# A change to a kernel

A Trainium2 kernel in raw Bass. Each change is traced through the code before it is run; then its result is given, and at the end why.

## The inputs

From the reference program:

~~~python
D_MODEL = 1024
BATCH = 1
SEQ = 512
DEPTH = 2
CHUNK = 64
SB_HEADS = 4
SB_HEAD_DIM = 64
SB_BLOCK = 128
GDN_HEADS = 4
GDN_HEAD_DIM = 128
GDN_CONV = 4
SC_WIDTH = 256
SC_CONV = 3
D_FF = 2816
PLE_DIM = 256
LN_EPS = 1e-5
NORM_EPS = 1e-6
ALPHA = (2 * DEPTH) ** 0.25
BETA = (8 * DEPTH) ** -0.25
SB_WIDTH = SB_HEADS * SB_HEAD_DIM
GDN_WIDTH = GDN_HEADS * GDN_HEAD_DIM
MIX_WIDTH = SB_WIDTH + GDN_WIDTH + SC_WIDTH
OFF_SB = 3 * SB_WIDTH
OFF_GDN_QKV = OFF_SB + 3 * GDN_WIDTH
OFF_GDN_Z = OFF_GDN_QKV + GDN_WIDTH
OFF_GDN_A = OFF_GDN_Z + GDN_HEADS
OFF_GDN_B = OFF_GDN_A + GDN_HEADS
IN_COLS = OFF_GDN_B + 3 * SC_WIDTH
HEAD_DIM = 128
N_MEM_TOK = 256
MEM_HEADS = 4
MEM_W = MEM_HEADS * HEAD_DIM
A_GROUPS = ((128, 1), (512, 4), (2048, 16))
N_A_GROUPS = len(A_GROUPS)
A_HEADS = 8
A_W = A_HEADS * HEAD_DIM
B_Q_HEADS = 8
B_KV_HEADS = 2
B_GROUP = B_Q_HEADS // B_KV_HEADS
B_W = B_Q_HEADS * HEAD_DIM
B_KV_W = B_KV_HEADS * HEAD_DIM
MIX_W = A_W
BRANCH_W = MIX_W + MEM_W
def setup_inputs(seed=0):
    out = dict(first_inputs(seed))
    for name, value in second_inputs(seed + 1).items():
        if name != "x":
            out[name + "_2"] = value
    return out
def setup_inputs(seed=0):
    import zlib
    import numpy as np
    out = dict(_drawn_inputs(seed))
    spreads = {}
    factors = {'gdn_norm_w': 8.0,
     'ple_b_gate': 8.0,
     'norm_g_2': 8.0,
     'mem_norm_g_2': 8.0,
     'mem_qn_g_2': 8.0,
     'mem_kn_g_2': 8.0,
     'qn_a_2': 8.0,
     'kn_a_2': 8.0,
     'qn_b_2': 8.0,
     'kn_b_2': 8.0}
    for name, (base, spread) in spreads.items():
        noise = np.random.default_rng([zlib.crc32(name.encode()), seed]).standard_normal(out[name].shape)
        drawn = base * np.exp(spread * noise) if base else spread * noise
        out[name] = __import__('jax').numpy.asarray(drawn.astype(out[name].dtype))
    for name, factor in factors.items():
        out[name] = (out[name] * factor).astype(out[name].dtype)
    return out
~~~

## The kernel

This version passes the check below. Parts that the changes do not touch are left out, as marked.

~~~python
from collections import namedtuple
from contextlib import ExitStack, contextmanager
import numpy as np
import concourse.bass as bass
from concourse import mybir
P = 128
S = 512
D = 1024
DC = D // P
DEPTH = 2
FF = 2816
FFC = FF // P
# ... lines 13 to 21 left out
N_MEM = 256
# ... lines 23 to 50 left out
M_ONES, M_IDENT, M_UPPER, M_SUFFIX, M_DIAG, M_CAUSAL, M_LEVEL = range(7)
# ... lines 52 to 56 left out
class Link:
    def __init__(self, eng, sem):
        self.eng, self.sem, self.n = eng, sem, 0
# ... lines 60 to 64 left out
    def loop(self, first, count, step):
        with self.eng.Fori(first, first + count) as i:
# ... lines 67 to 70 left out
            done = self.n
# ... lines 72 to 86 left out
def build(nc, T):
    g = Chip()
    with ExitStack() as ctx:
# ... lines 90 to 103 left out
        g.T, squares = place("T", (P, 7, S), F32)
        g.SQ, _ = place("square_parts", (P, 2, S), F32R, squares)
        g.vec, _ = place("vec", (P, N_VEC), F32)
        g.mat, _ = place("mat", (P, N_MAT, P), F32)
        g.small, _ = place("small", (P, 16, 16), F32)
        g.ones, _ = place("ones_r", (P, P), F32R)
# ... lines 110 to 114 left out
        def over(name, shape, dt, kib):
            t, off = place(name, shape, dt, arena + kib * 1024)
            assert off + int(np.prod(shape[1:])) * (2 if dt == BF16 else 4) <= end, name
            return t
# ... lines 119 to 142 left out
        g.QR = over("qk", (P, 2, 6, S), F32, 24)
        g.O = over("o", (P, 12, S), F32, 48)
# ... lines 145 to 157 stand in the diff
        g.G = over("gate", (P, 12, S), F32, 24)
        g.BV = over("b_v", (P, 4, 256), F32, 0)
        g.BK = over("b_k", (P, 2, S), F32, 4)
# ... lines 161 to 167 stand in the diff
            sbvt_done sbv_copied z_mm zs_done ln_done sp_done suf_done arg_done att_done sbo_done
            mixsrc_done mixhi_done mixlo_done qksq_done ss_done ssr_done qkn_done
# ... lines 170 to 172 left out
            value_mm rope_read memhi_done memlo_done qraw_done qsq_done sqhi_done sqlo_done ones_done qss_mm qrs_done qk_done vcopy_done
# ... lines 174 to 178 left out
        block.sync(lambda sp: sync_program(nc, sp, g, T))
        block.gpsimd(lambda pool: pool_program(nc, pool, g, T))
        block.scalar(lambda act: act_program(nc, act, g, T))
        block.vector(lambda dve: dve_program(nc, dve, g, T))
        block.tensor(lambda pe: pe_program(nc, pe, g, T))
# ... lines 184 to 190 stand in the diff
def memory_rest(i, groups):
    u0, r0 = BASE["AB"][i], R_MEM[i]
    ops = [Sum(r0, N_MEM), Sum(r0 + 1, N_MEM)]
    for t in range(2, 4):
        ops += [Unit("mem_k", u0 + 4 + t, t, r0 + t, None), Sum(r0 + t, N_MEM)]
# ... lines 196 to 206 left out
    for half in range(2):
# ... lines 208 to 308 left out
SUMS = DC - 1
# ... lines 310 to 325 left out
def summed(n, j, half=0):
    return SUM_AT[n] + j + 1 + (half if j in late(n) else 0)
def squared(n, j, half=0):
# ... lines 329 to 366 left out
def sync_program(nc, sp, g, T):
    s = g.s
    w = T["weights"]
    def load(k, u, wait):
        src = w[u, :, :]
        if wait is not None:
            sp.wait_ge(s.lo_ready, wait)
        sp.dma_start(g.raw[:, k, :], src).then_inc(g.raw_landed[k], 16)
    for u in range(RING):
        load(u, u, None)
        if u == 0:
# ... lines 378 to 383 stand in the diff
            sp.wait_ge(s.lo_ready, i * RING + (k - RING + 1))
            sp.dma_start(g.raw[:, k, :], src).then_inc(g.raw_landed[k], 16)
    for u in range(N_UNITS // RING * RING, N_UNITS):
        load(u % RING, u, u - RING + 1)
    for j in range(DC):
        sp.wait_ge(s.y_done, Y_TAIL + 8 + j + 1)
        sp.dma_start(T["out"][:, j, :], g.Y[:, j, :]).then_inc(s.out_landed, 16)
    sp.wait_ge(s.out_landed, 16 * DC)
def pool_program(nc, pool, g, T):
    s = g.s
    def low(k, ready):
        pool.wait_ge(s.hi_ready, ready)
        for part in (slice(0, UNIT // 2), slice(UNIT // 2, UNIT)):
            ins = pool.tensor_tensor(g.wl[:, k, part], g.raw[:, k, part], g.wh[:, k, part], ALU.subtract)
        ins.then_inc(s.lo_ready, 1)
# ... lines 399 to 410 left out
    def square_low(r, width):
        cols = square_cols(r, width)
        pool.wait_ge(s.sqhi_done, parts(r))
        pool.tensor_tensor(g.SQ[:, 0, cols], g.T[:, 0, cols], g.SQ[:, 1, cols], ALU.subtract).then_inc(s.sqlo_done, 1)
# ... lines 415 to 435 left out
def act_program(nc, act, g, T):
    s, ps, flat = g.s, g.ps, g.flat
    link = Link(act, s.act_link)
    fn = nc.scalar.activation
    eps_ffn, eps_ln, eps_rms, one = (g.small[:, 15, k:k + 1] for k in range(4))
    def vec(name, k, n=1):
        return g.vec[:, VEC[name][0] + k:VEC[name][0] + k + n]
    def log_exp_tables():
        act.preload_act_table_set("natural_log_exp_and_others")
    def hi(u0, i=0):
# ... lines 446 to 449 left out
        if u0 >= RING:
            act.wait_ge(s.unit_done, i * RING + (u0 - RING + 1))
        fn(g.wh[:, k, :], g.raw[:, k, :], ACT.Copy).then_inc(s.hi_ready, 1)
# ... lines 453 to 462 left out
    def square(n, j, half=None):
        cols = slice(0, S) if half is None else HALVES[half]
# ... lines 465 to 471 left out
    def inv_sqrt(out, src, scale, eps, sem):
        link(fn(out, src, ACT.Ln, scale=scale, bias=eps))
        fn(out, out, ACT.Exp, scale=-0.5).then_inc(sem, 1)
# ... lines 475 to 478 left out
    def deviation(n, half, eps):
        act.wait_ge(s.var_done, 2 * n + half + 1)
        _, rstd = norm_bank(g, n, half)
# ... lines 482 to 484 left out
        fn(rstd, log, ACT.Exp, scale=-0.5).then_inc(s.std_done, 1)
    def x_rstd(i, part):
        total, rstd, _ = rms_bank(g, i, part)
        log = g.T[:, 5, X_PARTS[i][part]]
        act.wait_ge(s.rsum_done, rsum(i, part, DC - 1))
        link(fn(log, total, ACT.Ln, scale=1.0 / D, bias=eps_rms))
        fn(rstd, log, ACT.Exp, scale=-0.5).then_inc(s.std_done, 1)
    def norm(n, eps, units, gates=None, middle=None):
        if n == 0:
            act.wait_ge(s.const_landed, 32)
            fn(g.ones[:, :], g.mat[:, M_ONES, :], ACT.Copy).then_inc(s.ones_done, 1)
# ... lines 496 to 511 left out
        for half in range(2):
            cols = HALVES[half]
            for j in range(DC):
                z, shift = norm_slot(g, n, j), vec("ln_b", 8 * n + j)
                act.wait_ge(s.norm_done, by_half(n, half, j))
                if n == 7:
                    if j >= 5:
                        act.wait_ge(s.rsum_done, rsum(0, half, j - 5))
                    fn(rms_square(g, 0, half, j), z, ACT.Square, bias=shift).then_inc(s.rsq_done, 1)
# ... lines 521 to 544 left out
    def x_square(j):
# ... lines 546 to 549 left out
            act.wait_ge(s.rsum_done, rsum(1, 0, j - 3))
        fn(rms_square(g, 1, 0, j), g.Y[:, j, :], ACT.Square).then_inc(s.rsq_done, 1)
# ... lines 552 to 558 stand in the diff
                    fn(rows_of(g.T[:, 4 + k, :]), classes(ps[:, k, :]), ACT.Silu).then_inc(s.silu_done, 1)
                else:
                    fn(g.T[:, 4 + k, :], ps[:, k, :], ACT.Silu).then_inc(s.silu_done, 1)
# ... lines 562 to 567 stand in the diff
                act.wait_ge(s.sort_in, j + 1)
                fn(g.Y[:, j, :], g.T[:, 4 + j % 2, :], ACT.Copy).then_inc(s.sort_out, 1)
        hi_many(v0, FFC // 2)
        w0 = v0 + FFC // 2
        hi(w0 + 4)
        hi(w0 + 5)
        for j in range(4):
            square(n, j)
        for k in range(2, 8):
            hi(w0 + k + 4)
# ... lines 578 to 580 left out
        square(n, 6)
        def arena():
# ... lines 583 to 589 stand in the diff
    def mix_hi(m, k, chunk, src):
        fn(g.XH[:, chunk, :], src, ACT.Copy).then_inc(s.mixhi_done, 1)
    def mixer(m):
        u0 = BASE[f"mix{m}"]
        for v in range(29):
            if v == 28:
                act.preload_act_table(ACT.Silu)
                act.wait_ge(s.unit_done, u0 + 29)
            for t in qk_tiles(v):
                if t >= 3:
                    act.wait_ge(s.qkn_done, 8 * m + t - 2)
                fn(g.T[:, 4 + t % 3, :], g.CV[:, t, :], ACT.Square).then_inc(s.qksq_done, 1)
# ... lines 602 to 632 left out
            if v == V_SBO:
                act.wait_ge(s.sbo_done, 4 * m + 4)
                act.wait_ge(s.gb_mm, 4 * m + 1)
                for k in range(2):
                    fn(sb_out(g, k), ps[:, 6 + k, :], ACT.Copy).then_inc(s.so_done, 1)
            h = sb_head(v, 0)
            if h is not None:
                sp = g.SP[:, h % 2, :]
# ... lines 641 to 645 left out
                fn(sp, sp, ACT.Ln, bias=one).then_inc(s.ln_done, 1)
# ... lines 647 to 650 left out
            if v == V_GATES:
# ... lines 652 to 656 left out
                fn(g.small[:, 8, 0:4], vec("a_log", 4 * m, 4), ACT.Exp).then_inc(s.gates_out, 1)
            if v in (17, 19):
                act.preload_act_table(ACT.Silu)
                for t in range(0, 8) if v == 17 else range(8, 12):
                    act.wait_ge(s.proj_evac, 29 * m + V_CONV + t + 1)
                    fn(g.CV[:, t, :], g.CV[:, t, :], ACT.Silu).then_inc(s.cvs_done, 1)
                log_exp_tables()
                act.wait_ge(s.cvs_done, 12 * m + (8 if v == 17 else 12))
        def turned(j):
            if j < STEPS - NT:
                act.wait_ge(s.turn_done, m * (STEPS - NT) + j + 1)
                fn(g.DD[:, j % NT, 0:2 * P], ps[:, 5 + 2 * (j % 2), 0:2 * P], ACT.Copy).then_inc(s.dcopy_done, 1)
        for j in range(2):
            turned(j)
        for e in range(m * (STEPS - NT), (m + 1) * (STEPS - NT)):
# ... lines 672 to 676 left out
            for h in range(2):
                at = slice(64 * h, 64 * h + 64)
                fn(g.XS[at, j % 2, :, at], x[at, :, at], ACT.Copy).then_inc(s.xcopy_done, 1)
# ... lines 680 to 687 left out
            if j in (15, 18, 21, 24):
                k = j // 3 - 5
                act.wait_ge(s.proj_evac, 29 * m + V_Z + k + 1)
                fn(g.PR[:, k, :], g.PR[:, k, :], ACT.Silu).then_inc(s.z_done, 1)
        log_exp_tables()
        for n in range(NT + 2):
            if n < NT:
# ... lines 695 to 698 left out
                fn(g.VN[:, :], ps[:, 1, :], ACT.Copy).then_inc(s.vn_done, 1)
# ... lines 700 to 704 left out
            if n < NT:
                act.wait_ge(s.o_mm, 4 * m + n + 1)
                fn(o, ps[:, 2, :].rearrange("p (h q) -> p h q", h=4), ACT.Copy).then_inc(s.o_copied, 1)
                act.wait_ge(s.o_copied, 4 * m + n + 1)
                fn(g.T[:, n, :].rearrange("p (h q) -> p h q", h=4), o, ACT.Square).then_inc(s.osq_done, 1)
            if n >= 2:
                cols = slice((n - 2) * P, (n - 1) * P)
                act.wait_ge(s.mixsrc_done, 4 * m + n - 1)
                fn(g.XH[:, 2:6, cols], g.CV[:, 0:4, cols], ACT.Copy).then_inc(s.mixhi_done, 1)
# ... lines 714 to 718 left out
    def ple(l):
        n, u0 = 4 * l + 3, BASE[f"ple{l}"]
        act.wait_ge(s.ple_landed, 16 * (l + 1))
        for k in range(2):
            fn(g.PH[:, k, :], g.PT_[:, k, :], ACT.Copy).then_inc(s.ph_done, 1)
        hi(u0 + 4)
        act.preload_act_table(ACT.Sigmoid)
        for j in range(early(n)):
            if j == 4:
                hi(u0 + 9)
            act.wait_ge(s.unit_done, max(gate_unit(u0, j), u0 + PROJ_UNIT[j // 4]) + 1)
            if j == 5:
                for t in range(2):
                    fn(g.PP[:, t, :], ps[:, 6 + t, :], ACT.Copy).then_inc(s.proj_copied, 1)
            if j >= 2:
                act.wait_ge(s.y_done, y_early(n, j - 2))
            fn(g.T[:, 4 + j % 2, :], ps[:, j % 4, :], ACT.Sigmoid, bias=vec("ple_b", 8 * l + j))\
                .then_inc(s.sig_done, 1)
# ... lines 737 to 749 stand in the diff
            if half == 0:
                act.wait_ge(s.late_mm, 2 * n + j - 5)
                act.wait_ge(s.y_done, y_early(n, j - 2))
            else:
                act.wait_ge(s.unit_done, gate_unit(u0, j) + 1)
# ... lines 755 to 758 left out
        act.wait_ge(s.consts_done, 7)
        norm(n, eps_ln, [u0 + 12, u0 + 13] + ([u0 + 14, u0 + 15] if l else []), gate)
    def qk_square(r, src, width=S):
        if roped(r):
            act.wait_ge(s.rope_read, r + 1 - (R_A if r < R_MEM[1] else R_A + 8))
# ... lines 764 to 766 left out
        cols = square_cols(r, width)
# ... lines 768 to 772 left out
        fn(g.T[:, 0, cols], src, ACT.Square).then_inc(s.qsq_done, 1)
        if r not in FAST:
            act.wait_ge(s.qsq_done, r + 1)
            fn(g.SQ[:, 1, cols], g.T[:, 0, cols], ACT.Copy).then_inc(s.sqhi_done, 1)
# ... lines 777 to 782 left out
        fn(rms_of(g, r, width), log, ACT.Exp, scale=-0.5).then_inc(s.qrs_done, 1)
    flat_t = g.T[:, :, :].rearrange("p a b -> p (a b)")
    def group(op):
        e0, n, k = op
        if 1 <= k <= n:
# ... lines 788 to 792 left out
            fn(flat_t[:, 2560:2560 + width], flat[:, 6 * S:6 * S + width], ACT.Copy).then_inc(s.ptc_done, 1)
        if k < n:
# ... lines 795 to 799 left out
            if e >= 2:
                act.wait_ge(s.pt_mm, e - 1)
# ... lines 802 to 818 stand in the diff
            _, _, slots = rms_bank(g, i, part)
            for j in range(DC):
                act.wait_ge(s.rms_done, rsq(i, part, j))
                fn(g.XH[:, j, X_PARTS[i][part]], slots[j % 2], ACT.Copy).then_inc(s.xhi_done, 1)
                after(j)
        def raw_squares():
            for t in range(2):
                qk_square(R_MEM[i] + t, g.MK[:, t, :], N_MEM)
        def first_half(j):
            if j == 2:
                hi(u0 + 6)
# ... lines 830 to 852 left out
    def finish(i, t):
        if t < 12:
            act.wait_ge(s.gate_done, 12 * i + t + 1)
            fn(g.G[:, t, :], g.G[:, t, :], ACT.Silu).then_inc(s.silu_g_done, 1)
        if t == 1:
            act.wait_ge(s.o_done, N_TILES_ATT[i])
        if t >= 1:
            act.wait_ge(s.gout_done, 12 * i + t)
            fn(g.OH[:, t - 1, :], g.O[:, t - 1, :], ACT.Copy).then_inc(s.ohi_done, 1)
    def attend(i):
# ... lines 863 to 867 left out
        for op in PLANS[i]:
            if not isinstance(op, Unit):
                item(op)
            else:
# ... lines 872 to 876 left out
                if op.kind == "gate":
                    act.wait_ge(s.unit_done, op.u + 1)
                    if op.t == 0:
                        act.wait_ge(s.qk_done, (R_MEM[1], R_B + 10)[i])
                    fn(g.G[:, op.t, :], ps[:, op.t % 2, :], ACT.Copy).then_inc(s.gate_done, 1)
                    if i == 0 and op.t == GATES_BEFORE:
                        act.preload_act_table(ACT.Silu)
                        for t in range(EARLY):
                            finish(i, t)
    def tail(i):
        u0 = BASE["AB"][i] + (U_A, U_B)[i] - 12
        if i == 1:
            act.preload_act_table(ACT.Silu)
        for t in range(0 if i else EARLY, 13):
            finish(i, t)
            if t >= 6 and t % 2 == 0:
# ... lines 893 to 907 stand in the diff
    hi(0)
    act.wait_ge(s.x_landed, 16)
    for j in range(DC):
        fn(g.XH[:, j, :], g.Y[:, j, :], ACT.Copy).then_inc(s.xhi_done, 1)
    for k in range(1, RING):
        hi(k)
    act.wait_ge(s.consts_done, 3)
# ... lines 915 to 923 left out
def dve_program(nc, dve, g, T):
    s, ps, flat = g.s, g.ps, g.flat
    link = Link(dve, s.dve_link)
    v = nc.vector
    ones, ident, upper = g.mat[:, M_ONES, :], g.mat[:, M_IDENT, :], g.mat[:, M_UPPER, :]
    def vec(name, k, n=1):
        return g.vec[:, VEC[name][0] + k:VEC[name][0] + k + n]
# ... lines 931 to 938 left out
    def add_up(acc, sq, j, sem, count):
        if j == 0:
            v.tensor_copy(acc, sq).then_inc(sem, 1)
        else:
            v.tensor_tensor(acc, acc, sq, ALU.add).then_inc(sem, 1)
        dve.wait_ge(sem, count)
    def sum_y(n, j, half=None):
        cols = slice(0, S) if half is None else HALVES[half]
# ... lines 947 to 951 left out
    def sum_sq(n, j, half=None):
        cols = slice(0, S) if half is None else HALVES[half]
# ... lines 954 to 958 left out
    def norm(n, write, middle=None):
# ... lines 960 to 983 left out
        def scaled(half, j):
            _, rstd = norm_bank(g, n, half)
# ... lines 986 to 990 left out
            v.scalar_tensor_tensor(out=norm_slot(g, n, j), in0=g.Y[:, j, HALVES[half]], scalar=vec("ln_g", 8 * n + j),
                                   in1=rstd, op0=ALU.mult, op1=ALU.mult).then_inc(s.norm_done, 1)
        def low(half, j):
            if n < 7:
# ... lines 995 to 997 left out
                v.scalar_tensor_tensor(out=g.XL[:, j, cols], in0=norm_slot(g, n, j), scalar=vec("ln_b", 8 * n + j),
                                       in1=g.XH[:, j, cols], op0=ALU.add, op1=ALU.subtract).then_inc(s.xlo_done, 1)
        late_part(0)
        variance(0)
        for half in range(2):
# ... lines 1003 to 1012 left out
                if half and j == 3 and middle is not None:
                    middle()
# ... lines 1015 to 1021 stand in the diff
                dve.wait_ge(s.unit_done, i * 4 + (u0 + 2 * k + 2))
                if c == 3:
                    v.tensor_tensor(rows_of(g.T[:, 6, :]), rows_of(g.T[:, 4 + k, :]), classes(ps[:, 2 + k, :]),
# ... lines 1025 to 1028 left out
                dve.wait_ge(s.gated_done, i * 2 + (FFC * c + k + 2))
                v.tensor_copy(g.HH[:, j, :].rearrange("p a n -> p (a n)"), g.T[:, 6, :]).then_inc(s.hhi_done, 1)
                dve.wait_ge(s.hhi_done, i * 2 + (FFC * c + k + 1))
# ... lines 1032 to 1037 stand in the diff
                    dve.wait_ge(s.sort_out, j - 1)
                v.tensor_copy(rows_of(g.T[:, 4 + j % 2, :]), classes(g.Y[:, j, :])).then_inc(s.sort_in, 1)
            dve.wait_ge(s.sort_out, DC)
        def write(j, half=None):
            cols = slice(0, S) if half is None else HALVES[half]
# ... lines 1043 to 1046 left out
        for j in range(early(n)):
            if j:
                sum_sq(n, j - 1)
            if j < 6:
                dve.wait_ge(s.unit_done, v0 + FFC // 2 + (-(-FFC * (j - 3) // DC) if j >= 4 else 0))
# ... lines 1052 to 1055 left out
        def write_late(j, half):
            if half == 0:
                dve.wait_ge(s.late_mm, 2 * n + 2)
            else:
                dve.wait_ge(s.unit_done, v0 + FFC)
            write(j, half)
        norm(n, write_late)
    def mix_low(m, k, chunk, src):
        dve.wait_ge(s.mixhi_done, 8 * m + k + 1)
        v.tensor_tensor(g.XL[:, chunk, :], src, g.XH[:, chunk, :], ALU.subtract).then_inc(s.mixlo_done, 1)
    def mixer(m):
# ... lines 1067 to 1094 left out
        def decays(n):
# ... lines 1096 to 1098 left out
            v.tensor_tensor(g.small[:, 6, 4 * n:4 * n + 4], heads(ps[:, 0, :])[:, :, P - 1],
                            g.small[:, 5, 4 * n:4 * n + 4], ALU.subtract).then_inc(s.kd_in, 1)
# ... lines 1101 to 1129 left out
        def step(j):
# ... lines 1131 to 1139 left out
            else:
                bank, lev = 4 + 2 * (k % 2), j // NT
# ... lines 1142 to 1149 left out
        for w in range(29):
# ... lines 1151 to 1184 left out
            if h is not None:
                sp = g.SP[:, h % 2, :]
# ... lines 1187 to 1195 left out
            if w == V_GATES + 1:
                dve.wait_ge(s.gates_out, m + 1)
                ga, sp, gg, beta = (g.small[:, k, :] for k in (0, 2, 3, 4))
# ... lines 1199 to 1273 left out
        def write(j, half=None):
# ... lines 1275 to 1279 left out
        for j in range(early(n)):
            if j:
                sum_sq(n, j - 1)
            dve.wait_ge(s.unit_done, v0 + j + 1)
            write(j)
            sum_y(n, j)
        def write_late(j, half):
            if half == 0:
                dve.wait_ge(s.late_mm, 2 * n + j - 5)
            else:
                dve.wait_ge(s.unit_done, v0 + j + 1)
            write(j, half)
        norm(n, write_late)
    def ple(l):
        n = 4 * l + 3
        for k in range(2):
            dve.wait_ge(s.ph_done, 2 * l + k + 1)
            v.tensor_tensor(g.PL[:, k, :], g.PT_[:, k, :], g.PH[:, k, :], ALU.subtract).then_inc(s.pl_done, 1)
        def write(j, half=None):
# ... lines 1299 to 1303 left out
        for j in range(early(n)):
# ... lines 1305 to 1310 left out
            if j == 3:
                for t in range(3):
                    sum_y(n, t)
# ... lines 1314 to 1323 stand in the diff
            if j == 6 and half == 0:
                dve.wait_ge(s.y_done, y_early(n, 5))
            else:
# ... lines 1327 to 1352 stand in the diff
    def qk_gain(r):
        if r % 56 < 8:
            return vec("mem_k" if r % 56 < 4 else "mem_q", r // 56)
        if r < R_MEM[1]:
            t = (r - R_A) % 6
            return vec("kn_a" if t % 2 else "qn_a", t // 2)
        return vec("kn_b" if r < R_B + 2 else "qn_b", 0)
    def qk_rope(r, u):
        x, gain, raw = normed(g, r), qk_gain(r), ps[:, r % 2, :]
        cos, sin = g.ROPE[:, 0, :], g.ROPE[:, 1, :]
        dve.wait_ge(s.consts_done, 7)
        dve.wait_ge(s.unit_done, u + 1)
        v.scalar_tensor_tensor(out=x, in0=raw, scalar=gain, in1=cos, op0=ALU.mult, op1=ALU.mult)
# ... lines 1366 to 1376 left out
        dve.wait_ge(s.rope_read, r + 1 - (R_A if r < R_MEM[1] else R_A + 8))
# ... lines 1378 to 1380 left out
    def qk_apply(r, width):
        x, rstd = normed(g, r), rms_of(g, r, width)
        dve.wait_ge(s.qrs_done, r + 1)
        dve.wait_ge(s.consts_done, 7)
        dve.wait_ge(s.qraw_done, r + 1)
        if roped(r):
            v.tensor_tensor(x, x, rstd, ALU.mult).then_inc(s.qk_done, 1)
# ... lines 1388 to 1392 left out
        kind, hd, c = att_kind(e)
# ... lines 1394 to 1419 left out
    def memory_raw(i):
        dve.wait_ge(s.unit_done, BASE["AB"][i] + 2)
        for t in range(2):
            v.tensor_copy(g.MK[:, t, :], key_out(g, i, t)).then_inc(s.qraw_done, 1)
    def x_norm(i, part):
        cols = X_PARTS[i][part]
        _, rstd, slots = rms_bank(g, i, part)
# ... lines 1427 to 1440 left out
    def memory_values(i):
        dve.wait_ge(s.unit_done, BASE["AB"][i] + 6)
# ... lines 1443 to 1463 left out
    def value_copy(op, c):
        done = 3 * (op.t // 4 if op.kind == "a_v" else 6)
        if c < NT - 1:
            dve.wait_ge(s.value_mm, done + c + 1)
        else:
            dve.wait_ge(s.unit_done, op.u + 1)
        out, src = (g.VV[:, op.t % 12 // 4, c, :], ps[:, c, :]) if op.kind == "a_v" else \
            (g.BV[:, c, :], ps[:, c, 0:256])
        v.tensor_copy(out, src).then_inc(s.vcopy_done, 1)
    def attend(i):
        dve.wait_ge(s.arena_landed, 16 * ARENA_LANDED[i])
# ... lines 1475 to 1479 left out
        for op in PLANS[i]:
            if not isinstance(op, Unit):
                item(op)
            else:
                ends = (op.kind, op.t) == ("b_v", 1) or op.kind == "a_v" and op.t % 4 == 3
                if ends:
                    first = 0 if (op.kind, op.t) == ("a_v", 15) else 2
# ... lines 1487 to 1498 left out
                elif op.r is not None:
                    qk_raw(op.r, op.u, normed(g, op.r), op.r % 2, N_MEM if op.kind == "mem_k" else S)
# ... lines 1501 to 1506 left out
    def tail(i):
        u0 = BASE["AB"][i] + (U_A, U_B)[i] - 12
        for t in range(0 if i else EARLY, 13):
# ... lines 1510 to 1517 stand in the diff
            for j in range(4 * half, 4 * half + 4):
                v.tensor_tensor(g.Y[:, j, :], g.Y[:, j, :], ps[:, j, :], ALU.add).then_inc(s.y_done, 1)
    v.memset(g.small[:, 15, 0:1], 4 * LN_EPS).then_inc(s.gated_done, 1)
    v.memset(g.small[:, 15, 1:2], LN_EPS).then_inc(s.consts_done, 1)
    v.memset(g.small[:, 15, 2:3], EPS).then_inc(s.consts_done, 1)
    v.memset(g.small[:, 15, 3:4], 1.0).then_inc(s.consts_done, 1)
    dve.wait_ge(s.x_landed, 16)
    for j in range(DC):
        dve.wait_ge(s.xhi_done, j + 1)
        v.tensor_tensor(g.XL[:, j, :], g.Y[:, j, :], g.XH[:, j, :], ALU.subtract).then_inc(s.xlo_done, 1)
    dve.wait_ge(s.const_landed, 32)
    for name in ("mem_q", "qn_a", "qn_b"):
        q = g.vec[:, VEC[name][0]:VEC[name][0] + VEC[name][1]]
        v.tensor_scalar(q, q, SCALE, None, ALU.mult).then_inc(s.consts_done, 1)
    v.tensor_scalar(g.small[:, 12, :], g.vec[:, VEC["ple_b"][0]:VEC["ple_b"][0] + 16], -1.0, None, ALU.mult)\
        .then_inc(s.consts_done, 1)
# ... lines 1534 to 1542 left out
def pe_program(nc, pe, g, T):
    s, ps, flat = g.s, g.ps, g.flat
    mm = nc.tensor.matmul
    ones, ident = g.mat[:, M_ONES, :], g.mat[:, M_IDENT, :]
    def weight(u):
        return g.wh[:, u % RING, :], g.wl[:, u % RING, :]
    def tile(u0, i, out, xh, xl, mid=(), joins=None):
        wh, wl = weight(u0)
        pe.wait_ge(s.lo_ready, i * RING + (u0 + 1))
# ... lines 1552 to 1563 left out
        ins.then_inc(s.unit_done, 1)
    def split_tiles(q, u0, outs):
        def part(half, tiles, last):
            cols = HALVES[half]
            for kc in range(DC):
# ... lines 1569 to 1575 left out
                for t in tiles:
                    wh, _ = weight(u0 + t)
                    ins = mm(outs[t][:, cols], wh[:, c], g.XL[:, kc, cols], start=False, stop=kc == DC - 1)
                    if last and kc == DC - 1:
                        ins.then_inc(s.unit_done, 1)
                if tiles == (0, 1) and kc == 2:
                    stats(q - 1, 1)
        pe.wait_ge(s.lo_ready, u0 + 2)
        part(0, (0, 1), False)
        pe.wait_ge(s.lo_ready, u0 + 3)
# ... lines 1586 to 1605 left out
    def out_phase(v0, chunks, hi, lo, ready, halves=2):
        per = chunks // 2
        for half in range(halves):
            u0 = v0 + per * half
            def unit(k, i, first, last):
# ... lines 1611 to 1627 left out
                ins.then_inc(s.unit_done, 1)
# ... lines 1629 to 1638 left out
    def half_tile(out, u, half, ready):
        wh, wl = weight(u)
        cols = HALVES[half]
        if half == 0:
            pe.wait_ge(s.lo_ready, u + 1)
# ... lines 1644 to 1649 left out
    def out_tiles(u0, n):
        def block(q, out, cols):
            kc, u = q % FFC, u0 + q // DC
            wh, wl = weight(u)
            if q % DC == 0 or q == 3 * FFC:
                pe.wait_ge(s.lo_ready, u + 1)
# ... lines 1656 to 1659 left out
        for q in range(3 * FFC):
            ins = block(q, ps[:, 4 + q // FFC, :], slice(0, S))
            if q % DC == DC - 1:
                ins.then_inc(s.unit_done, 1)
# ... lines 1664 to 1668 left out
        for q in range(3 * FFC, 4 * FFC):
            ins = block(q, ps[:, LATE_BANK[0][7, 1], 0:HALF], HALVES[1])
            if q % DC == DC - 1:
                ins.then_inc(s.unit_done, 1)
            if q == 9 * DC - 1:
                stats(n, 0)
    def stats(n, half):
        cols = HALVES[half]
        total, squares = norm_bank(g, n, half)
        if n == 0:
            pe.wait_ge(s.const_landed, 32)
        pe.wait_ge(s.ysum_done, summed(n, 6, half))
        mm(total, ones, g.T[:, 0, cols], start=True, stop=False)
        pe.wait_ge(s.sqsum_done, summed(n, 6, half))
        mm(squares, ones, g.T[:, 1, cols], start=False, stop=False, skip_group_check=True)
        pe.wait_ge(s.ylate_done, y_late(n, half, LAST))
        mm(total, ones, g.Y[:, LAST, cols], start=False, stop=True).then_inc(s.stat_done, 1)
        pe.wait_ge(s.sq_done, squared(n, LAST, half))
        mm(squares, ones, g.T[:, 2 + LAST % 2, cols], start=False, stop=True, skip_group_check=True)\
            .then_inc(s.stat_done, 1)
    def rms_stats(i, part, first, end):
        out, _, _ = rms_bank(g, i, part)
        if X_EARLY[i] and first == X_EARLY[i]:
            pe.wait_ge(s.xsum_done, X_EARLY[i])
            mm(out, ones, g.T[:, 1, :], start=True, stop=False).then_inc(s.rsum_done, 1)
# ... lines 1694 to 1704 stand in the diff
        banks = (0, 2, 1, 3)
# ... lines 1706 to 1717 stand in the diff
        out_tiles(v0 + FFC // 2, n)
    def join_x(m, j):
        k, lev = j % NT, j // NT
        pe.wait_ge(s.c_done, m * STEPS + j + 1)
        if lev:
            pe.wait_ge(s.e_done, m * STEPS + j - NT + 1)
            for pair in range(2):
                c = slice(pair * P, (pair + 1) * P)
                ins = mm(ps[:, k, c], g.C[:, j % 2, c], blocks(g.E[:, k, 2 * pair * P:2 * (pair + 1) * P], lev, 1),
                         start=True, stop=True)
        else:
            for h in range(HEADS):
                c = slice(h * P, (h + 1) * P)
                ins = nc.tensor.transpose(ps[:, k, c], g.C[:, j % 2, c], ident)
        ins.then_inc(s.xmat_done, 1)
    def mixer(m):
        u0 = BASE[f"mix{m}"]
        first_tiles(mixer_norm(m), u0, [ps[:, b, :] for b in range(3)])
        for v in range(3, 29):
            bank = mix_bank(v)
# ... lines 1738 to 1783 left out
            for t in qk_tiles(v):
# ... lines 1785 to 1789 left out
                mm(ps[:, t % 3, :], ones, g.T[:, 4 + t % 3, :], start=True, stop=True).then_inc(s.ss_done, 1)
# ... lines 1791 to 1863 left out
        def out_chunk(t, kc, first=False, last=False):
# ... lines 1865 to 1869 left out
        def output_sum(n):
# ... lines 1871 to 1873 left out
            mm(ps[:, 4, :], ones, g.T[:, n, :], start=True, stop=True).then_inc(s.oss_mm, 1)
# ... lines 1875 to 1914 left out
        for kc in range(2, 6):
            for t in range(3):
                ins = out_chunk(t, kc, last=kc == 5)
                if kc == 5:
                    ins.then_inc(s.unit_done, 1)
# ... lines 1920 to 1929 left out
    def ple(l):
        n, u0 = 4 * l + 3, BASE[f"ple{l}"]
        def projection(half):
            u = u0 + PROJ_UNIT[half]
            wh, wl = weight(u)
            pe.wait_ge(s.lo_ready, u + 1)
            for jj in range(4):
                for kk in range(2):
                    c = slice((2 * jj + kk) * P, (2 * jj + kk + 1) * P)
# ... lines 1939 to 1941 left out
            ins.then_inc(s.unit_done, 1)
        first_tiles(n, u0, [ps[:, jj, :] for jj in range(3)])
        pe.wait_ge(s.pl_done, 2 * l + 2)
# ... lines 1945 to 1957 stand in the diff
        pe.wait_ge(s.y_done, y_early(n, 5))
        half_tile(ps[:, LATE_BANK[3][6, 1], 0:HALF], gate_unit(u0, 6), 1, s.unit_done)
        stats(n, 0)
        half_tile(ps[:, LATE_BANK[3][7, 1], 0:HALF], gate_unit(u0, 7), 1, s.unit_done)
    def value_unit(u, v, kks, width, hi, lo, cols, banks, mid=(), freed=None, after=None):
        wh, wl = weight(u)
        pe.wait_ge(s.lo_ready, u + 1)
        order = range(len(cols)) if after is None else (0, 1, 3, 2)
        end = (v + 1) * kks == DC and len(cols) == NT
        for i, t in enumerate(order):
# ... lines 1968 to 1976 left out
            for kk in range(kks):
                kc = v * kks + kk
                w = slice(kk * width, (kk + 1) * width)
                first, last = kc == 0, kc == DC - 1
# ... lines 1981 to 1985 left out
        ins.then_inc(s.unit_done, 1)
# ... lines 1987 to 1989 left out
        kind, hd, c = att_kind(e)
# ... lines 1991 to 1999 left out
        kind, hd, c = att_kind(e)
# ... lines 2001 to 2006 left out
    def group(op):
# ... lines 2008 to 2036 left out
        if k < n:
            e = e0 + k
            kind, hd, _ = att_kind(e)
            pe.wait_ge(s.qk_done, R_A + 6 * (hd + 1) if kind == "a" else
                       R_B + 3 + hd if kind == "b" else R_MEM[e // 48] + 5 + hd)
# ... lines 2042 to 2049 left out
    def memory(i):
        u0 = BASE["AB"][i]
        def key(t):
# ... lines 2053 to 2059 stand in the diff
            rms_stats(0, 0, 0, 4)
            key(1)
# ... lines 2062 to 2080 left out
    def item(op):
        if isinstance(op, Group):
            group(op)
        else:
            r, width = op
            cols, out = square_cols(r, width), ps[:, 2, 0:width]
            if r:
                pe.wait_ge(s.qrs_done if width == N_MEM else s.qk_done, r)
            if r in FAST:
                pe.wait_ge(s.qsq_done, r + 1)
                mm(out, ones, g.T[:, 0, cols], start=True, stop=True).then_inc(s.qss_mm, 1)
            else:
# ... lines 2093 to 2095 left out
                mm(out, g.ones[:, :], g.SQ[:, 0, cols], start=False, stop=True).then_inc(s.qss_mm, 1)
    def attend(i):
        for op in PLANS[i]:
# ... lines 2099 to 2112 left out
            elif op.kind == "gate":
                pe.wait_ge(s.qraw_done, (R_MEM[1], R_B + 10)[i])
# ... lines 2115 to 2117 left out
            else:
# ... lines 2119 to 2124 left out
                if op.kind == "mem_k":
                    tile(op.u, 0, ps[:, op.r % 2, 0:N_MEM], g.MH, g.ML, op.mid)
                else:
                    tile(op.u, 0, ps[:, op.r % 2, :], g.XH, g.XL, op.mid)
    def tail(i):
        u0 = BASE["AB"][i] + (U_A, U_B)[i] - 12
        pe.wait_ge(s.o_done, N_TILES_ATT[i])
# ... lines 2132 to 2139 stand in the diff
        mixer(l)
        ffn(2 * l + 1, 4 * l + 2)
# ... lines 2142 to 2158 left out
        for half in range(2):
# ... lines 2160 to 2186 left out
    for half in range(2):
# ... lines 2188 to 2250 left out
def kernel(**inputs):
# ... lines 2252 to 2255 left out
    arrays = {
# ... lines 2257 to 2259 left out
        "mem_t": feature_major(x["mem_2"][0]),
# ... lines 2261 to 2266 left out
    arrays = {k: np.ascontiguousarray(v) for k, v in arrays.items()}
    assert arrays["weights"].shape == (N_UNITS, P, UNIT)
# ... lines 2269 to 2274 stand in the diff
    out = np.empty((S, D), np.float32)
    out[CLASS_ORDER] = r.results[0]["out_t"].transpose(2, 1, 0).reshape(S, D)
    return out.reshape(1, S, D)
~~~

## The check

Each version is built for the chip and then run in the instruction-level simulator with its race detector on. The run must end, and the outputs must be finite and agree with the reference within bounds. A version can fail by a data race, a semaphore race, a deadlock, NaN or inf, wrong values, a read of memory that it has not written, or a refusal by the build. The simulator fills memory that was never written with NaN and refuses most reads of bytes that still belong to an earlier tile.

## Change 1, to the kernel above

~~~diff
--- before.py
+++ after.py
@@ -145,13 +145,17 @@
         g.MASK = over("masks", (P, NT, 768), BF16, 72)
         g.ROPE = over("rope", (P, 2, S), F32, 78)
         g.RS = over("rstd", (P, 2, S), F32, 82)
-        g.MT = over("mem_tmp", (P, 4, N_MEM), F32, 82)
         g.TR = over("rope_partner", (P, S), F32, 86)
         g.OH = over("o_hi", (P, 12, S), F32R, 0)
         g.OL = over("o_lo", (P, 12, S), F32R, 24)
-        g.MEM = over("mem", (P, DC, N_MEM), F32, 48)
+        g.MEM = over("mem", (P, DC, N_MEM), F32, 60)
+        g.NH = tuple(over(f"norm_hi{i}", (P, DC, N_MEM), F32R, k) for i, k in enumerate((68, 24)))
+        g.NL = tuple(over(f"norm_lo{i}", (P, DC, N_MEM), F32R, k) for i, k in enumerate((76, 32)))
         g.MH = over("mem_hi", (P, DC, N_MEM), F32R, 56)
         g.ML = over("mem_lo", (P, DC, N_MEM), F32R, 64)
+        g.NORM = tuple(tuple(over(f"norm{i}{h}", (P, DC, N_MEM), F32, k + 8 * h) for h in range(2))
+                       for i, k in enumerate((68, 24)))
+        g.MSPLIT = tuple(over(f"mem_split{h}", (P, DC, N_MEM), F32, 56 + 8 * h) for h in range(2))
         g.MK = over("mem_k", (P, 4, N_MEM), F32, 48)
         g.MV = over("mem_v", (P, 2, S), F32, 52)
         g.MQ = over("mem_q", (P, 4, S), F32, 56)
@@ -161,7 +165,7 @@
         g.BQ = over("b_q", (P, 8, S), F32, 8)
         g.ps = ctx.enter_context(nc.psum_tensor("ps", [P, 8, S], F32))
         g.flat = g.ps[:, :, :].rearrange("p b n -> p (b n)")
-        names = """x_landed const_landed arena_landed ple_landed hi_ready lo_ready unit_done consts_done
+        names = """x_landed const_landed arena_landed ple_landed mem_landed mem_stored hi_ready lo_ready unit_done consts_done
             silu_done gated_done hhi_done hlo_done y_done ylate_done late_mm ysum_done sq_done sqsum_done stat_done
             var_done std_done centre_done norm_done x_done xhi_done xlo_done mean_sq rsq_done rsum_done xsum_done mem_sq mem_sum mem_stat mem_std mem_rms dve_link act_link out_landed
             ph_done pl_done sig_done proj_evac cvs_done z_done
@@ -184,7 +188,7 @@
 Unit = namedtuple("Unit", "kind u t r mid")
 Sum = namedtuple("Sum", "r width")
 Group = namedtuple("Group", "e0 n k")
-R_MEM, E_MEM, ARENA_LANDED = (0, 56), (0, 48), (3, 5)
+R_MEM, E_MEM, ARENA_LANDED = (0, 56), (0, 48), (2, 3)
 R_A, E_A, R_B, E_B = 8, 16, 64, 64
 V_MEM, V_A, V_B = (0, 26), 2, 28
 N_TILES_ATT = (48, 96)
@@ -378,6 +382,7 @@
             sp.dma_start(g.Y[:, :, :], T["x_t"]).then_inc(s.x_landed, 16)
     sp.dma_start(g.vec[:, :], T["vecs"]).then_inc(s.const_landed, 16)
     sp.dma_start(g.mat[:, :, :], T["mats"]).then_inc(s.const_landed, 16)
+    sp.dma_start(g.MEM[:, :, :], T["mem_t"]).then_inc(s.mem_landed, 16)
     with sp.Fori(1, N_UNITS // RING) as i:
         for k in range(RING):
             src = w[bass.ds(sp.snap(i * RING + k), 1), :, :].rearrange("a p n -> p (a n)")
@@ -552,7 +557,7 @@
     def ffn(c, n):
         u0, v0 = BASE[f"in{c}"], BASE[f"out{c}"]
         act.preload_act_table(ACT.Silu)
-        with act.Fori(0, FFC // 2) as i:
+        def pair(i):
             for k in range(2):
                 act.wait_ge(s.unit_done, i * 4 + (u0 + 2 * k + 1))
                 if c == 3:
@@ -562,6 +567,21 @@
                 hi(u0 + 2 * k + 4, i)
                 act.wait_ge(s.gated_done, i * 2 + (FFC * c + k + 1))
                 hi(u0 + 2 * k + 5, i)
+        done = 0
+        if c == 0:
+            done = 4
+            pair(0)
+            act.wait_ge(s.mem_landed, 16)
+            memory_squares()
+            pair(1)
+            memory_rstd()
+            act.preload_act_table(ACT.Silu)
+            pair(2)
+            memory_split(0)
+            pair(3)
+            memory_split(1)
+        with act.Fori(done, FFC // 2) as i:
+            pair(i)
         log_exp_tables()
         if c == 3:
             for j in range(DC):
@@ -583,7 +603,7 @@
             act.wait_ge(s.unit_done, v0 + FFC)
             act.dma_start(g.PT_[:, :, :], T["p_t"][:, c // 2, :, :]).then_inc(s.ple_landed, 16)
             if c == 3:
-                act.dma_start(g.MEM[:, :, :], T["mem_t"]).then_inc(s.arena_landed, 16)
+                memory_load(0)
                 act.dma_start(g.MASK[:, :, :], T["masks"]).then_inc(s.arena_landed, 16)
                 act.dma_start(g.ROPE[:, :, :], T["rope_a"]).then_inc(s.arena_landed, 16)
         norm(n, eps_ffn, [w0 + 12, w0 + 13, w0 + 14], None, arena if c % 2 else None)
@@ -737,13 +757,6 @@
             hi(u0 + 5 + j + j // 4)
             if j >= 1:
                 square(n, j - 1)
-            if l == 1 and j == 2:
-                act.wait_ge(s.arena_landed, 16 * ARENA_LANDED[0])
-                memory_squares(0)
-            if l == 1 and j == 3:
-                log_exp_tables()
-                memory_split(0)
-                act.preload_act_table(ACT.Sigmoid)
         log_exp_tables()
         def gate(j, half):
             cols, out = HALVES[half], g.T[:, 4 + j % 2, HALVES[half]]
@@ -802,17 +815,28 @@
             src = buf if kind == "a" else ps[:, 4 + e % 2, 0:width]
             fn(buf, src, ACT.Exp, scale=-1.0 if kind == "a" else 1.0, bias=g.small[:, 9, e % 2:e % 2 + 1],
                accum_out=g.small[:, 10, e % 2:e % 2 + 1]).then_inc(s.p_done, 1)
-    def memory_squares(i):
+    def memory_squares():
         for j in range(DC):
             if j >= 2:
-                act.wait_ge(s.mem_sum, SUMS * i + j - 1)
-            fn(g.MT[:, 1 + j % 2, :], g.MEM[:, j, :], ACT.Square).then_inc(s.mem_sq, 1)
+                act.wait_ge(s.mem_sum, j - 1)
+            fn(g.T[:, 1 + j % 2, 0:N_MEM], g.MEM[:, j, :], ACT.Square).then_inc(s.mem_sq, 1)
+    def memory_rstd():
+        log_exp_tables()
+        act.wait_ge(s.mem_stat, 1)
+        inv_sqrt(g.T[:, 3, 0:N_MEM], ps[:, 4, 0:N_MEM], 1.0 / D, eps_rms, s.mem_std)
     def memory_split(i):
-        act.wait_ge(s.mem_stat, i + 1)
-        inv_sqrt(g.MT[:, 3, :], ps[:, (1, 0)[i], 0:N_MEM], 1.0 / D, eps_rms, s.mem_std)
         for j in range(DC):
             act.wait_ge(s.mem_rms, 8 * i + j + 1)
-            fn(g.MH[:, j, :], g.MT[:, 1 + j % 2, :], ACT.Copy).then_inc(s.memhi_done, 1)
+            fn(g.NH[i][:, j, :], g.T[:, 1 + j % 2, 0:N_MEM], ACT.Copy).then_inc(s.memhi_done, 1)
+        act.wait_ge(s.memhi_done, 8 * i + 8)
+        act.dma_start(T["mem_split"][i, 0, :, :, :], g.NORM[i][0][:, :, :]).then_inc(s.mem_stored, 16)
+        act.wait_ge(s.memlo_done, 8 * i + 8)
+        act.dma_start(T["mem_split"][i, 1, :, :, :], g.NORM[i][1][:, :, :]).then_inc(s.mem_stored, 16)
+    def memory_load(i):
+        if i == 0:
+            act.wait_ge(s.mem_stored, 64)
+        act.dma_start(g.MSPLIT[0][:, :, :], T["mem_split"][i, 0, :, :, :]).then_inc(s.mem_landed, 16)
+        act.dma_start(g.MSPLIT[1][:, :, :], T["mem_split"][i, 1, :, :, :]).then_inc(s.mem_landed, 16)
     def memory(i):
         u0 = BASE["AB"][i]
         def split(part, after):
@@ -893,15 +917,11 @@
                 hi(u0 + t // 2 - 3 + 4)
         if i == 0:
             act.wait_ge(s.olo_done, 12)
-            act.dma_start(g.MEM[:, :, :], T["mem_t"]).then_inc(s.arena_landed, 16)
+            memory_load(1)
             act.dma_start(g.ROPE[:, :, :], T["rope_b"]).then_inc(s.arena_landed, 16)
         for v in range(4, 12):
-            if i == 0 and v == 6:
-                act.wait_ge(s.arena_landed, 16 * ARENA_LANDED[1])
-                memory_squares(1)
             if i == 0 and v == 7:
                 log_exp_tables()
-                memory_split(1)
                 for j in range(X_EARLY[1]):
                     x_square(j)
             hi(u0 + v + 4)
@@ -1015,7 +1035,7 @@
             low(half, DC - 1)
     def ffn(c, n):
         u0, v0 = BASE[f"in{c}"], BASE[f"out{c}"]
-        with dve.Fori(0, FFC // 2) as i:
+        def pair(i):
             for k in range(2):
                 j = bass.ds(i * 2 + k, 1)
                 dve.wait_ge(s.silu_done, i * 2 + (FFC * c + k + 1))
@@ -1032,6 +1052,21 @@
                 v.tensor_tensor(g.HL[:, j, :].rearrange("p a n -> p (a n)"), g.T[:, 6, :],
                                 g.HH[:, j, :].rearrange("p a n -> p (a n)"), ALU.subtract).then_inc(s.hlo_done, 1)
                 dve.wait_ge(s.hlo_done, i * 2 + (FFC * c + k + 1))
+        done = 0
+        if c == 0:
+            done = 6
+            pair(0)
+            memory_sums()
+            pair(1)
+            pair(2)
+            memory_norm(0)
+            pair(3)
+            memory_norm(1)
+            pair(4)
+            pair(5)
+            dve.wait_ge(s.mem_stored, 64)
+        with dve.Fori(done, FFC // 2) as i:
+            pair(i)
         if c == 3:
             for j in range(DC):
                 if j >= 2:
@@ -1314,10 +1349,6 @@
                     sum_sq(n, t)
             if j >= 3:
                 sum_y(n, j)
-            if l == 1 and j == 2:
-                memory_sums(0)
-            if l == 1 and j == 3:
-                memory_norm(0)
         def write_late(j, half):
             dve.wait_ge(s.sig_done, 10 * l + 2 * half + j + 1)
             dve.wait_ge(s.proj_copied, 2 * l + j - 5)
@@ -1327,26 +1358,24 @@
                 dve.wait_ge(s.ylate_done, y_late(n, half, j) - 1)
             write(j, half)
         norm(n, write_late, (lambda: memory_raw(0)) if l == 1 else None)
-    def rms(src, gain, hi, lo, temp, rstd, cols, sem, k0, sem_hi, hi0, sem_lo, lo0):
+    def memory_sums():
+        for j in range(SUMS):
+            dve.wait_ge(s.mem_sq, j + 1)
+            add_up(g.T[:, 0, 0:N_MEM], g.T[:, 1 + j % 2, 0:N_MEM], j, s.mem_sum, j + 1)
+    def memory_norm(i):
+        dve.wait_ge(s.mem_std, 1)
         def rest(j):
-            dve.wait_ge(sem_hi, hi0 + j + 1)
-            v.tensor_tensor(lo[:, j, cols], temp[j % 2], hi[:, j, cols], ALU.subtract).then_inc(sem_lo, 1)
+            dve.wait_ge(s.memhi_done, 8 * i + j + 1)
+            v.tensor_tensor(g.NL[i][:, j, :], g.T[:, 1 + j % 2, 0:N_MEM], g.NH[i][:, j, :], ALU.subtract)\
+                .then_inc(s.memlo_done, 1)
         for j in range(DC):
-            if j >= 2:
-                dve.wait_ge(sem_lo, lo0 + j - 1)
-            v.scalar_tensor_tensor(out=temp[j % 2], in0=src[:, j, cols], scalar=vec(gain[0], gain[1] + j), in1=rstd,
-                                   op0=ALU.mult, op1=ALU.mult).then_inc(sem, 1)
+            if 8 * i + j >= 2:
+                dve.wait_ge(s.memlo_done, 8 * i + j - 1)
+            v.scalar_tensor_tensor(out=g.T[:, 1 + j % 2, 0:N_MEM], in0=g.MEM[:, j, :], scalar=vec("mem_g", 8 * i + j),
+                                   in1=g.T[:, 3, 0:N_MEM], op0=ALU.mult, op1=ALU.mult).then_inc(s.mem_rms, 1)
             if j >= 1:
                 rest(j - 1)
         rest(DC - 1)
-    def memory_sums(i):
-        for j in range(SUMS):
-            dve.wait_ge(s.mem_sq, 8 * i + j + 1)
-            add_up(g.MT[:, 0, :], g.MT[:, 1 + j % 2, :], j, s.mem_sum, SUMS * i + j + 1)
-    def memory_norm(i):
-        dve.wait_ge(s.mem_std, i + 1)
-        rms(g.MEM, ("mem_g", 8 * i), g.MH, g.ML, [g.MT[:, 1, :], g.MT[:, 2, :]], g.MT[:, 3, :], slice(0, N_MEM),
-            s.mem_rms, 8 * i, s.memhi_done, 8 * i, s.memlo_done, 8 * i)
     def qk_raw(r, u, out, bank, width=S):
         dve.wait_ge(s.unit_done, u + 1)
         v.tensor_copy(out, ps[:, bank, 0:width]).then_inc(s.qraw_done, 1)
@@ -1510,8 +1539,6 @@
             finish(i, t)
         for half in range(2):
             if i == 0 and half:
-                memory_sums(1)
-                memory_norm(1)
                 for j in range(X_EARLY[1]):
                     x_sum(j)
             dve.wait_ge(s.unit_done, u0 + 6 * half + 6)
@@ -1694,11 +1721,13 @@
         for j in range(first, end):
             pe.wait_ge(s.rsq_done, rsq(i, part, j))
             mm(out, ones, rms_square(g, i, part, j), start=j == 0, stop=j == DC - 1).then_inc(s.rsum_done, 1)
-    def memory_stats(i, bank):
-        pe.wait_ge(s.mem_sum, SUMS * (i + 1))
-        pe.wait_ge(s.mem_sq, 8 * i + 8)
-        mm(ps[:, bank, 0:N_MEM], ones, g.MT[:, 0, :], start=True, stop=False)
-        mm(ps[:, bank, 0:N_MEM], ones, g.MT[:, 1 + SUMS % 2, :], start=False, stop=True).then_inc(s.mem_stat, 1)
+    def memory_stats():
+        out = ps[:, 4, 0:N_MEM]
+        pe.wait_ge(s.const_landed, 32)
+        pe.wait_ge(s.mem_sum, SUMS)
+        mm(out, ones, g.T[:, 0, 0:N_MEM], start=True, stop=False)
+        pe.wait_ge(s.mem_sq, 8)
+        mm(out, ones, g.T[:, 1 + SUMS % 2, 0:N_MEM], start=False, stop=True).then_inc(s.mem_stat, 1)
     def ffn(c, n):
         u0, v0 = BASE[f"in{c}"], BASE[f"out{c}"]
         done = 3 if c else 1
@@ -1706,12 +1735,19 @@
         first_tiles(n, u0, [ps[:, b, :] for b in banks[:done]])
         for k in range(done, 4):
             tile(u0 + k, 0, ps[:, banks[k], :], g.XH, g.XL)
-        with pe.Fori(1, FFC // 2) as i:
+        def pair(i):
             for k in range(2):
                 pe.wait_ge(s.silu_done, i * 2 + (FFC * c + k - 1))
                 tile(u0 + 2 * k, i, ps[:, k, :], g.XH, g.XL)
                 pe.wait_ge(s.gated_done, i * 2 + (FFC * c + k))
                 tile(u0 + 2 * k + 1, i, ps[:, 2 + k, :], g.XH, g.XL)
+        first = 1
+        if c == 0:
+            first = 2
+            pair(1)
+            memory_stats()
+        with pe.Fori(first, FFC // 2) as i:
+            pair(i)
         pe.wait_ge(s.silu_done, FFC * (c + 1))
         pe.wait_ge(s.gated_done, FFC * (c + 1) + 1)
         out_phase(v0, FFC, g.HH, g.HL, lambda k, half, i: pe.wait_ge(s.hlo_done, i * 8 + (FFC * c + 2 * k + 2)), 1)
@@ -1945,13 +1981,9 @@
         projection(0)
         tile(gate_unit(u0, 3), 0, ps[:, 3, :], g.XH, g.XL)
         pe.wait_ge(s.y_done, y_early(n, 1))
-        if l == 1:
-            memory_stats(0, 1)
         tile(gate_unit(u0, 4), 0, ps[:, 0, :], g.XH, g.XL)
         pe.wait_ge(s.y_done, y_early(n, 3))
         projection(1)
-        if l == 1:
-            pe.wait_ge(s.mem_std, 1)
         tile(gate_unit(u0, 5), 0, ps[:, 1, :], g.XH, g.XL)
         for j in late(n):
             half_tile(ps[:, LATE_BANK[3][j, 0], 0:HALF], gate_unit(u0, j), 0, s.late_mm)
@@ -2053,7 +2085,7 @@
             tile(u0 + t, 0, key_out(g, i, t), g.MH, g.ML)
         def value(t):
             value_unit(u0 + 2 + t, t, 2, S, g.MH, g.ML, natural[0:2], VALUE_BANK[i])
-        pe.wait_ge(s.memlo_done, 8 * i + 8)
+        pe.wait_ge(s.mem_landed, 16 * (2 * i + 3))
         if i == 0:
             key(0)
             stats(7, 1)
@@ -2132,8 +2164,6 @@
         pe.wait_ge(s.gate_done, 12 * i + 12)
         def ready(k, half, _):
             pe.wait_ge(s.olo_done, 12 * i + 2 * k + 2)
-            if i == 0 and half and k == 2:
-                memory_stats(1, 0)
         out_phase(u0, 12, g.OH, g.OL, ready)
     for l in range(DEPTH):
         ffn(2 * l, 4 * l)
@@ -2269,6 +2299,7 @@
     nc = _bacc.Bacc("TRN2", target_bir_lowering=False, num_devices=1)
     T = {k: nc.dram_tensor("in_" + k, a.shape, mybir.dt.from_np(a.dtype), kind="ExternalInput").ap()
          for k, a in arrays.items()}
+    T["mem_split"] = nc.dram_tensor("mem_split", (2, 2, P, DC, N_MEM), F32, kind="Internal").ap()
     T["out"] = nc.dram_tensor("out_t", (P, DC, S), F32, kind="ExternalOutput").ap()
     build(nc, T)
     r = _run(nc, [{"in_" + k: a for k, a in arrays.items()}], core_ids=[0])
~~~

### Trace

1. Hunks, in order.
- build: drops `g.MT`; `g.MEM` moves from 48 to 60 KiB; new views `NH`/`NL` (F32R) and `NORM` (F32) at 68/76 and 24/32, and `MSPLIT` (F32) at 56 and 64 over `MH`/`ML`.
- names: `mem_landed`, `mem_stored`. `ARENA_LANDED` becomes (2, 3).
- SP: loads `mem_t` at the start.
- ACT ffn: body becomes `pair(i)`; c == 0 peels four trips with memory work between. `arena()` and `tail(0)` call `memory_load`. ple and tail lose squares and splits.
- ACT memory functions: use `g.T` rows 1 to 3, bank 4 and DRAM `mem_split`.
- DVE ffn: peels six trips; `rms` is removed; ple and tail lose sums and norms.
- PE: `memory_stats` moves to ffn 0, bank 4; `memory` waits on `mem_landed`; ple and tail lose stats and a `mem_std` wait.
- Host: an Internal DRAM tensor (2, 2, P, DC, N_MEM).

2. Arena bytes in ffn 0. The placement of `HH` and `HL` is left out. 22 chunks of 2 KiB make 44 KiB each, and `TR` ends at 88, which fits `HH` at 0 and `HL` at 44. On that layout trip i writes `HL` at 44+4i and `HH` at 4i. `MEM` at 60..68 is `HL` chunks 8 to 11, trips 4 and 5. `NORM[0]` at 68..84 is `HL` chunks 12 to 19, and `NORM[1]` at 24..40 is `HH` chunks 12 to 19, both trips 6 to 9. DVE finishes `memory_norm(1)` before `pair(4)`, and does `dve.wait_ge(s.mem_stored, 64)` before trip 6. The peel counts match these boundaries exactly.

3. Can `pair(4)` overwrite `MEM` while it is read? The last reader is the DVE multiply j=7 of norm(1). `rest(7)` then waits `memhi_done` 16, which ACT raises only after `mem_rms` 16. ACT's squares end before `mem_stat`, hence before `mem_std`. All reads have completed by then.

4. Squares and sums. ACT j=0 and 1 write T[1] and T[2]; j=2 waits `mem_sum` 1, the add that read T[1]; j=7 waits 6, the add j=5 that read T[2]. DVE adds j=0..6, each after `mem_sq` j+1 and each followed by its own wait in `add_up`. PE waits `mem_sum` 7 and `mem_sq` 8, then reads T[0] and T[1+7%2] = T[2], which is square 7. All eight chunks are counted once. `const_landed` 32 covers `ones`.

5. Norm slots. `memory_norm(0)` j=0 rewrites T[1] after `mem_std` 1, which follows PE's reads; T[1]'s last sum was DVE's own, already waited. At j=2 it waits `memlo_done` 1. For i=1, j=0, the wait is 8+0-1 = 7: chunk 6, the last T[1] user, whose `rest(6)` had waited `memhi_done` 7. At j=7, 14. T[3] is rewritten later by ACT's squares, but ACT waits `memlo_done` 16 first, and that follows the last read of T[3].

6. Does the interleaving lock?
- PE runs pair(1) needing units 4 to 7, which ACT's pair(0) split, silu 1 and 2, and gated 2 and 3. These come from pair(0) on ACT and DVE.
- Stats then needs squares and sums, both placed directly after pair(0).
- ACT pair(1) needs PE pair(1). `memory_rstd` needs the stats that follow it.
- DVE pair(2) needs ACT pair(2), after rstd; PE trip 2 uses units prepared in ACT pair(1).
- split(0) and norm(0) both follow pair(2) and ping-pong by `mem_rms` and `memhi_done`; ACT's wait for `memlo_done` 8 is met by `rest(7)`. The same holds after pair(3).
- DVE's wait for 64 needs four DMAs that ACT issued before trip 4.
No cycle appears. PE's loop starts at 2, ACT's at 4, DVE's at 6, so no trip is lost or repeated.

7. PSUM bank 4. Pairs use banks 0 to 3. ACT's Ln reads bank 4 and `link` completes it before later Silu increments; PE waits `silu_done` 22 before the output phase. The read precedes any new write to bank 4.

8. Stores and loads. Each store waits its eight completions (`memhi_done` 8i+8, `memlo_done` 8i+8) before `dma_start`. All sides are F32, so no cast meets the HWDGE restriction; the F32 views exist for that. Four stores reach only the full 64, and every waiter uses 64, so no partial value is trusted. `mem_landed` goes 16, 48, 80, and PE waits 48 and 80. Shapes (P, 8, 256) agree.

9. Load destinations 56..72. `memory_load(0)` runs after `unit_done` v0+FFC, when PE has finished the `HH`/`HL` reads. It lands earlier than the old `MH` writes; `PT_` and its neighbours are placed in left-out lines. The old `MH`/`ML` writes happened before PE's `projection(1)`, so `PH` and `PL` cannot lie there; `PT_` stays unseen. `memory_load(1)` covers `O` chunks 4 to 11 (48..72), and `olo_done` 12 means ACT's and DVE's reads of `O` are over.

10. Waits that went away. PE's old `memlo_done` 16 also implied that DVE had read banks 0 to 3 in the half-0 adds of tail(0). Does `mem_landed` 80 lose that? `key` banks are in left-out code. PE still waits `lo_ready` for the new units, whose `hi` calls come at v=8 and later on ACT, after the `x_square` calls at v=7, which read Y[j] and so need the adds. Their wait lines and `X_EARLY` are left out. For ple, the dropped `mem_std` guarded bank 1; gate 5 still follows `y_early(n, 3)`, after the sigmoid of tile 1.

11. `ARENA_LANDED`: masks and rope_a give 32, rope_b gives 48, which is what DVE's `attend` awaits. The old ACT wait on it served only `MEM` as printed.

12. Tables and names. Squares and copies are filler functions; `memory_rstd` switches to log/exp and then `preload_act_table(ACT.Silu)` precedes pair(2). `eps_rms` is covered by ACT's `consts_done` 3, and `mem_g` by DVE's `const_landed` 32. `rms` and `MT` have no other printed use; the body of `x_norm` is left out, but it is long enough to be its own loop.

13. Weighing. No fault follows from the printed lines. The riskiest access is the DMA store of `NORM` beside the loop that refills `HL` and `HH`; `dve.wait_ge(s.mem_stored, 64)` before trip 6 closes it. What remains is unseen: `PT_` placement, the tail banks, and the builder's view of F32R data loaded through F32 aliases. The forecast is a pass.

Verdict before the run: it passes the check (chance of passing: 77 in 100).

### Result

The version read memory that it had not written, or went out of bounds.

~~~text
RuntimeError: Attempt to read data for sbuf tensor norm00_102 (id: 59) accessed memory that's potentially conflicting with
  - norm_hi0_96 (line 94, 
~~~

## Why change 1 failed

Another version passed the same check. Against the failing version:

~~~diff
--- before.py
+++ after.py
@@ -153,9 +153,6 @@
         g.NL = tuple(over(f"norm_lo{i}", (P, DC, N_MEM), F32R, k) for i, k in enumerate((76, 32)))
         g.MH = over("mem_hi", (P, DC, N_MEM), F32R, 56)
         g.ML = over("mem_lo", (P, DC, N_MEM), F32R, 64)
-        g.NORM = tuple(tuple(over(f"norm{i}{h}", (P, DC, N_MEM), F32, k + 8 * h) for h in range(2))
-                       for i, k in enumerate((68, 24)))
-        g.MSPLIT = tuple(over(f"mem_split{h}", (P, DC, N_MEM), F32, 56 + 8 * h) for h in range(2))
         g.MK = over("mem_k", (P, 4, N_MEM), F32, 48)
         g.MV = over("mem_v", (P, 2, S), F32, 52)
         g.MQ = over("mem_q", (P, 4, S), F32, 56)
@@ -829,14 +826,14 @@
             act.wait_ge(s.mem_rms, 8 * i + j + 1)
             fn(g.NH[i][:, j, :], g.T[:, 1 + j % 2, 0:N_MEM], ACT.Copy).then_inc(s.memhi_done, 1)
         act.wait_ge(s.memhi_done, 8 * i + 8)
-        act.dma_start(T["mem_split"][i, 0, :, :, :], g.NORM[i][0][:, :, :]).then_inc(s.mem_stored, 16)
+        act.dma_start(T["mem_split"][i, 0, :, :, :], g.NH[i][:, :, :].bitcast(F32)).then_inc(s.mem_stored, 16)
         act.wait_ge(s.memlo_done, 8 * i + 8)
-        act.dma_start(T["mem_split"][i, 1, :, :, :], g.NORM[i][1][:, :, :]).then_inc(s.mem_stored, 16)
+        act.dma_start(T["mem_split"][i, 1, :, :, :], g.NL[i][:, :, :].bitcast(F32)).then_inc(s.mem_stored, 16)
     def memory_load(i):
         if i == 0:
             act.wait_ge(s.mem_stored, 64)
-        act.dma_start(g.MSPLIT[0][:, :, :], T["mem_split"][i, 0, :, :, :]).then_inc(s.mem_landed, 16)
-        act.dma_start(g.MSPLIT[1][:, :, :], T["mem_split"][i, 1, :, :, :]).then_inc(s.mem_landed, 16)
+        act.dma_start(g.MH[:, :, :].bitcast(F32), T["mem_split"][i, 0, :, :, :]).then_inc(s.mem_landed, 16)
+        act.dma_start(g.ML[:, :, :].bitcast(F32), T["mem_split"][i, 1, :, :, :]).then_inc(s.mem_landed, 16)
     def memory(i):
         u0 = BASE["AB"][i]
         def split(part, after):
~~~

The message names the pair: `norm00` was read while its bytes conflict with `norm_hi0`. `over` makes each of them a separate tensor, both at `68` KiB in the arena. ACT writes with `fn(g.NH[i][:, j, :], ...)`, under `norm_hi0`. After `act.wait_ge(s.memhi_done, 8 * i + 8)` with i = 0, it stores `g.NORM[i][0][:, :, :]`, which is `norm00`. Nothing was ever written under that name, so the first store in `memory_split(0)` is refused.

The rule comes from the check's text and the message: most reads, this store's among them, must use the tensor that owns the bytes, and an equal address does not transfer ownership.

In hunk 2, `g.NH[i][:, :, :].bitcast(F32)` and its `NL` twin keep the tensor and change only the dtype. Hunk 1 deletes the aliases. Hunk 2 also loads into `g.MH` and `g.ML`; the old loads wrote `g.MSPLIT` while PE read `g.MH` and `g.ML`, so the same refusal would likely have followed (not run).

Addresses match (68/76 and 24/32), sizes match, and the waits are unchanged, so by the code a chip would store the same bytes. Only the checker objects; the repair satisfies its ownership rule and alters no data movement.

The trace in hindsight. Step 8 went wrong: "All sides are F32, so no cast meets the HWDGE restriction; the F32 views exist for that." It checked dtype, shape and waits, and assumed that an equal address made the read good. The check's "refuses most reads of bytes that still belong to an earlier tile", beside the separate names `norm_hi{i}` and `norm{i}{h}` in `over(...)`, showed the refusal before the run: no printed line writes `g.NORM`. Step 1 had listed the views, but no step asked who writes each name. Step 13 mentioned F32 aliases only on the load side and left that open; its "No fault follows from the printed lines" was false, since the printed lines show the unwritten `g.NORM` being read.

Two smaller slips. Step 9 gives "(48..72)" for chunks 4 to 11 of `O`; they span 56..72. It also says the old `MH` writes preceded PE's `projection(1)`; the old code has `pe.wait_ge(s.mem_std, 1)` after that call, so the printed lines do not establish this.

To carry over. When a change adds a second tensor over existing bytes to alter the dtype, check for each read that the bytes were last written under that same tensor; a `bitcast` of the written tensor keeps the owner.
